# A change to a kernel

A Trainium2 kernel in raw Bass. Each change is traced through the code before it is run; then its result is given, and at the end why.

## The inputs

From the reference program:

~~~python
D_MODEL = 1024
BATCH = 1
SEQ = 512
DEPTH = 2
BLOCK = 128
A_WIDTH = D_MODEL // 2
A_HEAD_DIM = 64
A_HEADS = A_WIDTH // A_HEAD_DIM
A_KV_HEADS = A_HEADS // 4
WINDOW = 128
B_WIDTH = D_MODEL - A_WIDTH
SSM_GROUP = 16
SSM_GROUPS = B_WIDTH // SSM_GROUP
SSM_STATE = 64
DT_MIN = 0.001
DT_MAX = 0.1
C_WIDTH = D_MODEL
C_HEADS = A_HEADS
C_HEAD_DIM = C_WIDTH // C_HEADS
C_KV_HEADS = C_HEADS // 4
IDX_HEADS = 8
IDX_DIM = 64
TOPK_MAX = 256
NUM_BUCKETS = 32
REL_MAX_DIST = 1024
EPS = 1e-6
NEG_INF = -1e30
EVEN_SPLITS = (A_WIDTH, A_KV_HEADS * A_HEAD_DIM, A_KV_HEADS * A_HEAD_DIM, A_WIDTH, B_WIDTH, B_WIDTH)
ODD_SPLITS = (C_WIDTH, C_KV_HEADS * C_HEAD_DIM, C_KV_HEADS * C_HEAD_DIM, C_WIDTH,
              IDX_HEADS * IDX_DIM, IDX_DIM, IDX_HEADS)
N_EVEN = (DEPTH + 1) // 2
N_ODD = DEPTH // 2
HEAD_DIM = 64
N_HEADS_TOTAL = D_MODEL // HEAD_DIM
N_MEM_HEADS = 4
N_MIX_HEADS = N_HEADS_TOTAL - N_MEM_HEADS
D_MIX = N_MIX_HEADS * HEAD_DIM
MEM_TOKENS = 256
D_FF = 2816
def setup_inputs(seed=0):
    out = dict(first_inputs(seed))
    for name, value in second_inputs(seed + 1).items():
        if name != "x":
            out[name + "_2"] = value
    return out
def setup_inputs(seed=0):
    import zlib
    import numpy as np
    out = dict(_drawn_inputs(seed))
    spreads = {}
    factors = {'norm_g': 3.103,
     'ev_q_norm_g': 8.0,
     'ev_k_norm_g': 8.0,
     'ev_sinks': 4.864,
     'ev_ssm_log_dt': 3.827,
     'ev_ssm_a_re': 200.0,
     'ev_ssm_a_im': 3.757,
     'ev_ssm_b_re': 4.757,
     'ev_ssm_b_im': 4.728,
     'ev_ssm_c_re': 4.676,
     'ev_ssm_c_im': 4.864,
     'ev_glu_b': 8.0,
     'od_q_norm_g': 8.0,
     'od_k_norm_g': 8.0,
     'norm_mem_2': 4.65,
     'conv_b_2': 18.815,
     'norm_ffn_2': 3.645,
     'b_forget_2': 54.024}
    for name, (base, spread) in spreads.items():
        noise = np.random.default_rng([zlib.crc32(name.encode()), seed]).standard_normal(out[name].shape)
        drawn = base * np.exp(spread * noise) if base else spread * noise
        out[name] = __import__('jax').numpy.asarray(drawn.astype(out[name].dtype))
    for name, factor in factors.items():
        out[name] = (out[name] * factor).astype(out[name].dtype)
    return out
~~~

## The kernel

This version passes the check below. Parts that the changes do not touch are left out, as marked.

~~~python
import math
from contextlib import ExitStack
import numpy as np
import concourse.bass as bass
from concourse import mybir
F32 = mybir.dt.float32
F32R = mybir.dt.float32r
BF16 = mybir.dt.bfloat16
I32 = mybir.dt.int32
ALU = mybir.AluOpType
ACT = mybir.ActivationFunctionType
P = 128
S = 512
T = S // P
D = 1024
KD = D // P
EPS = 1e-6
NEG = -1e30
BIG = 3e38
MAGIC = 12582912.0
AH, AD, AKV = 8, 64, 2
CH, CD, CKV = 8, 128, 2
IH, ID = 8, 64
# ... lines 24 to 32 left out
BX = 640
C_NORM_G, C_MIX, C_MEM, C_FFN, C_GLU, C_SKIP, C_EQ, C_EK, C_OQ, C_OK = 0, 16, 32, 48, 64, 72, 76, 77, 78, 79
C_CONV = 80
C_COLS = C_CONV + 2 * 176
RAW, SPLIT, SLOT, PIECE = 2, 3, 2048, 512
class Signal:
    def __init__(self, ctx, nc, name):
        self.s = ctx.enter_context(nc.semaphore(name))
        self.base = 0
    def at(self, n):
        return self.base + n
    def passed(self, n):
        self.base += n
class Tally:
    def __init__(self, s, base):
        self.s, self.base = s, base
    def at(self, n):
        return self.base + n
class Weights:
    def __init__(self, ctx, nc):
        self.slots = []
        self.raw = ctx.enter_context(nc.sbuf_tensor("w_raw", [P, RAW, SLOT], F32))
        self.hi = ctx.enter_context(nc.sbuf_tensor("w_hi", [P, SPLIT, SLOT], F32R))
        self.lo = ctx.enter_context(nc.sbuf_tensor("w_lo", [P, SPLIT, SLOT], F32R))
        self.loaded = [ctx.enter_context(nc.semaphore(f"w_loaded{i}")) for i in range(RAW)]
        self.hi_done = ctx.enter_context(nc.semaphore("w_hi_done"))
        self.split_done = ctx.enter_context(nc.semaphore("w_split_done"))
        self.used = ctx.enter_context(nc.semaphore("w_used"))
        self.sent = 0
        self.cut = 0
        self.arrived = [0] * RAW
        self.need = []
    def add(self, kk, nn, pieces):
        self.slots.append((kk, nn, pieces))
        r = (len(self.slots) - 1) % RAW
        self.arrived[r] += 16 * len(pieces)
        self.need.append(self.arrived[r])
    def load(self, sp, until):
        for n in range(self.sent, min(len(self.slots), until + RAW + SPLIT)):
            kk, nn, pieces = self.slots[n]
            if n >= RAW:
                sp.wait_ge(self.split_done, n - RAW + 1)
            dst = self.raw[:, n % RAW, 0:kk * nn].rearrange("p (k n) -> p k n", k=kk)
            for c, src in pieces:
                sp.dma_start(dst[:, :, c:c + src.shape[2]], src).then_inc(self.loaded[n % RAW], 16)
            self.sent = n + 1
    def split(self, pool, until):
        for n in range(self.cut, min(len(self.slots), until + SPLIT)):
            kk, nn, _ = self.slots[n]
            size = kk * nn
            raw, hi, lo = self.raw[:, n % RAW, 0:size], self.hi[:, n % SPLIT, 0:size], self.lo[:, n % SPLIT, 0:size]
            pool.wait_ge(self.loaded[n % RAW], self.need[n])
            if n >= SPLIT:
                pool.wait_ge(self.used, n - SPLIT + 1)
            for c in range(0, size, PIECE):
                ins = pool.tensor_scalar(hi[:, c:min(c + PIECE, size)], raw[:, c:min(c + PIECE, size)], 1.0, 1.0, ALU.mult, ALU.mult)
            ins.then_inc(self.hi_done, 1)
            pool.wait_ge(self.hi_done, n + 1)
            for c in range(0, size, PIECE):
                ins = pool.tensor_tensor(lo[:, c:min(c + PIECE, size)], raw[:, c:min(c + PIECE, size)], hi[:, c:min(c + PIECE, size)].bitcast(F32), ALU.subtract)
            ins.then_inc(self.split_done, 1)
# ... lines 94 to 98 left out
def block_kernel(nc, t, out):
    ctx = ExitStack()
    with ctx:
        sb = lambda name, shape, dt=F32: ctx.enter_context(nc.sbuf_tensor(name, shape, dt))
        sig = lambda name: Signal(ctx, nc, name)
        W = Weights(ctx, nc)
        def tiles(w, k0, kk):
            return w[k0 * P:(k0 + kk) * P, :].rearrange("(k p) n -> p k n", p=P)
        def wide(w, c0, width, kd=KD):
            first = len(W.slots)
            for c in range(c0, c0 + width, 256):
                n = min(256, c0 + width - c)
                W.add(kd, n, [(0, tiles(w, 0, kd)[:, :, c:c + n])])
            return first
        def deep(w, k_first, k_tiles):
            first = len(W.slots)
            for half in range(2):
                for k in range(k_first, k_first + k_tiles, 4):
                    kk = min(4, k_first + k_tiles - k)
                    W.add(kk, 512, [(0, tiles(w, k, kk)[:, :, half * 512:half * 512 + 512])])
# ... lines 119 to 125 stand in the diff
        w_ev_v = wide(ev, AW + 128, 128)
        w_ev_ga = wide(ev, AW + 256, 512)
        w_ev_gb = wide(ev, AW + 256 + 1024, 512)
        w_glu = len(W.slots)
        for half in range(2):
# ... lines 131 to 133 left out
        w_od_qi = [wide(od, 2 * CW + 512, 256), 0]
# ... lines 135 to 137 left out
        w_od_qi[1] = wide(od, 2 * CW + 512 + 256, 256)
        w_od_k = wide(od, CW, 256)
        w_od_q = wide(od, 0, CW)
        w_od_v = wide(od, CW + 256, 256)
        w_od_gate = wide(od, CW + 512, CW)
        def deep_half(w, half, k_first, k_tiles):
            first = len(W.slots)
# ... lines 145 to 150 left out
        HALF = FC // 2
# ... lines 152 to 156 left out
        for layer in range(2):
# ... lines 158 to 170 left out
            for part in range(2):
                first = len(W.slots)
# ... lines 173 to 179 left out
        x_hi = sb("x_hi", [P, KD, S], F32R)
        x_lo = sb("x_lo", [P, KD, S], F32R)
        col = sb("col", [P, C_COLS])
        ident = sb("ident", [P, P])
        head_sum = sb("head_sum", [P, 2, 40])
        eps_col = sb("eps_col", [P, 1])
        pih_col = sb("pih_col", [P, 1])
        neg_sink = sb("neg_sink", [P, AH])
        seam_stat = sb("seam_stat", [P, 3, T])
        ps = ctx.enter_context(nc.psum_tensor("ps", [P, 8, 512], F32))
        bias_rows = nc.dram_tensor("bias_rows", [2, AH, BX], F32, kind="Internal")
        dve_link, act_link = sig("dve_link"), sig("act_link")
        def linker(eng, link):
            def run(ins):
                link.passed(1)
                ins.then_inc(link.s, 1)
                eng.wait_ge(link.s, link.base)
            return run
        def stage():
            return nc.Block()
        sem = lambda name: ctx.enter_context(nc.semaphore(name))
        counts = {}
        def tally(name, total):
            s, base = counts[name] if name in counts else (sem(name), 0)
            counts[name] = (s, base + total)
            return Tally(s, base)
# ... lines 206 to 212 left out
        class Out:
            def __init__(self, slots, groups, operand, banks, order=None):
                self.slots, self.groups, self.operand, self.banks = slots, groups, operand, banks
                natural = [k for k0, kk in groups for k in range(k0, k0 + kk)]
                self.order = (order or natural, natural)
                self.summed, self.added = tally("out_summed", 6), tally("out_added", 8)
            def part(self, pe, half, g, tile, ks=None):
                k0, kk = self.groups[g]
                hi, lo = W.parts(self.slots[half][g])
# ... lines 222 to 226 left out
            def add(self, dve, half, tile):
                if tile < T - 1:
                    dve.wait_ge(self.summed.s, self.summed.at(3 * half + tile + 1))
                else:
                    dve.wait_ge(W.used, self.slots[half][-1] + 1)
                hv = h[:, tile, half * 512:half * 512 + 512]
                dve.tensor_tensor(hv, hv, ps[:, self.banks[half][tile], :], ALU.add).then_inc(self.added.s, 1)
            def last_half(self, pe):
                n = len(self.groups)
                for g in range(n - 2):
                    pe.wait_ge(W.split_done, self.slots[1][g] + 1)
                    for tile in range(T):
                        mm = self.part(pe, 1, g, tile)
                    mm.then_inc(W.used, 1)
                pe.wait_ge(W.split_done, self.slots[1][-2] + 1)
                for tile in range(2):
                    self.part(pe, 1, n - 2, tile)
                pe.wait_ge(W.split_done, self.slots[1][-1] + 1)
            def last_tile(self, pe, tile):
                n = len(self.groups)
                for g in range(n - 1 if tile < 2 else n - 2, n):
                    mm = self.part(pe, 1, g, tile)
                    if tile == T - 1:
                        mm.then_inc(W.used, 1)
# ... lines 251 to 258 stand in the diff
                return ps[:, self.banks[k // 2], (k % 2) * 256:(k % 2) * 256 + 256]
            def x(self, v, k, half):
                return v[:, k, 256 * half:256 * half + 256]
            def turn(self, pe, tile):
                pe.wait_ge(self.scaled.s, self.scaled.at(tile + 1))
                for k in range(KD):
                    mm = pe.transpose(self.bank(k)[:, (tile % 2) * P:(tile % 2) * P + P], self.normed[:, tile % 2, k * P:(k + 1) * P],
                                      ident[:, :])
                    if tile % 2 == 1 and k % 2 == 1:
                        mm.then_inc(self.turned.s, 1)
            def begin(self, pe, slot, banks, half, n=P):
                hi, lo = W.parts(slot)
                for k in range(KD):
                    pe.wait_ge(self.x_ready.s, self.x_ready.at(KD * half + k + 1))
                    for j, bank in enumerate(banks):
                        mm = product(pe, ps[0:n, bank, 256 * half:256 * half + 256], [v[:, k, j * P:j * P + n] for v in (hi, lo)],
                                     [self.x(v, k, half) for v in (x_hi, x_lo)], k == 0, k == KD - 1, False)
                return mm
            def tensor(self, pe, first, banks, n=P):
                out_ = self.out
                out_.last_half(pe)
                for tile in range(T - 1):
                    out_.last_tile(pe, tile)
                self.turn(pe, 0)
# ... lines 283 to 292 stand in the diff
                self.turn(pe, 2)
                self.turn(pe, 3)
                pe.wait_ge(W.split_done, first + 2)
                self.begin(pe, first + 1, banks[2:], 0, n)
                self.begin(pe, first, banks[0:2], 1).then_inc(W.used, 1)
                self.begin(pe, first + 1, banks[2:], 1, n).then_inc(W.used, 1)
            def preload(self, act):
                linker(act, act_link)(act.activation(seam_stat[:, 0, 0:1], eps_col[:, 0:1], ACT.Sqrt))
            def scalar(self, act):
# ... lines 302 to 311 stand in the diff
                    act.activation(seam_stat[:, 1, tile:tile + 1], seam_stat[:, 0, tile:tile + 1], ACT.Sqrt, scale=1.0 / D,
                                   bias=eps_col[:, 0:1]).then_inc(self.rooted.s, 1)
                    act.wait_ge(self.inverted.s, self.inverted.at(tile + 1))
                    act.activation(normed[:, tile % 2, :], h[:, tile, :], ACT.Copy,
                                   scale=seam_stat[:, 2, tile:tile + 1]).then_inc(self.scaled.s, 1)
                def hi(half):
                    for k in range(4, KD):
                        act.wait_ge(self.turned.s, self.turned.at(4 * half + k // 2 + 1))
                        act.activation(self.x(x_hi, k, half), self.bank(k), ACT.Copy,
                                       scale=col[:, self.gain + k:self.gain + k + 1]).then_inc(self.hi_ready.s, 1)
                for tile in range(3):
                    scaled(tile)
                hi(0)
                scaled(3)
                hi(1)
            def vector(self, dve):
                link = linker(dve, dve_link)
                def inverse(tile):
                    dve.wait_ge(self.rooted.s, self.rooted.at(tile + 1))
                    dve.reciprocal(seam_stat[:, 2, tile:tile + 1], seam_stat[:, 1, tile:tile + 1]).then_inc(self.inverted.s, 1)
                def low(k, half):
                    if k >= 4:
                        dve.wait_ge(self.hi_ready.s, self.hi_ready.at(4 * half + (2 if k < 6 else 4)))
                    gain = col[:, self.gain + k:self.gain + k + 1]
                    dve.scalar_tensor_tensor(self.x(x_lo, k, half), self.bank(k), gain, self.x(x_hi, k, half).bitcast(F32),
                                             ALU.mult, ALU.subtract).then_inc(self.x_ready.s, 1)
                def high_low(k, half):
                    dve.wait_ge(self.turned.s, self.turned.at(4 * half + k // 2 + 1))
# ... lines 340 to 347 stand in the diff
                add(2)
                high_low(0, 0)
                high_low(1, 0)
                inverse(2)
                high_low(2, 0)
                high_low(3, 0)
                low(4, 0)
                low(5, 0)
# ... lines 356 to 361 stand in the diff
                for k in range(4, KD):
                    low(k, 1)
        class EvenLayer:
            Q = 4
            C = S // Q
            N = 4 * T
            def __init__(self):
                self.at = at_a
                place = at_a
                self.normed = place("a_normed", 30, [P, 2, D])
                self.q, self.k = place("a_q", 0, [P, 4, S]), place("a_k", 8, [P, 2, S])
                self.v = place("a_v", 12, [P, T, 2 * AD])
# ... lines 374 to 396 left out
                self.neg, self.brow = place("neg_rows", 2.75, [AH, 2, BX]), place("brow", 7.75, [AH, 2, BX])
                self.ident_in, self.cols_in, self.ssm_in, self.bc_in, self.rel_in, self.sink_in = (
                    sem("a_" + n) for n in ("ident_in", "cols_in", "ssm_in", "bc_in", "rel_in", "sink_in"))
                self.time_in, self.sum_in, self.eps_ready, self.zeroed, self.bias_made, self.brow_ready, self.rows_stored = (
                    sem("a_" + n) for n in ("time_in", "sum_in", "eps_ready", "zeroed", "bias_made", "brow_ready", "rows_stored"))
                self.window_in, self.h_in, self.sin_asked, self.sin_ready, self.b_ready, self.b_spread = (
                    sem("a_" + n) for n in ("window_in", "h_in", "sin_asked", "sin_ready", "b_ready", "b_spread"))
                self.c_ready, self.c_spread, self.turns_ready, self.table_ready, self.t_made, self.t_ready = (
                    sem("a_" + n) for n in ("c_ready", "c_spread", "turns_ready", "table_ready", "t_made", "t_ready"))
                self.v_made, self.v_first, self.v_free, self.X_ready, self.y_made, self.y_ready, self.gelu_done = (
                    sem("a_" + n) for n in ("v_made", "v_first", "v_free", "X_ready", "y_made", "y_ready", "gelu_done"))
                self.split_y, self.block_done, self.evacuated, self.squared, self.sq_summed, self.root_ready = (
                    sem("a_" + n) for n in ("split_y", "block_done", "evacuated", "squared", "sq_summed", "root_ready"))
                self.inv_ready, self.spread, self.spread_free, self.scored, self.logged, self.expd = (
                    sem("a_" + n) for n in ("inv_ready", "spread", "spread_free", "scored", "logged", "expd"))
                self.scaled, self.turned, self.copied, self.summed, self.freed, self.glu_summed = (
                    sem("a_" + n) for n in ("scaled", "turned", "copied", "summed", "freed", "glu_summed"))
# ... lines 414 to 424 stand in the diff
                for i, (slot, j) in enumerate(rest):
                    b.append((slot, j, i % 3))
                for i in range(4):
                    b.append((w_ev_gb + i // 2, i % 2, 7 - 2 * (i % 2)))
                self.units = b
                def operand(k):
                    if k < 4:
                        return self.att_hi[:, k, :], self.att_lo[:, k, :]
                    return x_hi[:, k, :], x_lo[:, k, :]
# ... lines 434 to 438 left out
                slot = self.units[m][0]
                return slot != "t" and all(u[0] != slot for u in self.units[m + 1:])
            def told(self, m):
                return sum(not self.ends(i) for i in range(4, m + 1))
# ... lines 443 to 453 stand in the diff
                W.load(sp, w_ev_q)
                sp.wait_ge(self.rows_stored, 32)
                sp.wait_ge(self.t_ready, 1)
                sp.wait_ge(self.turns_ready, 4)
                sp.dma_start(self.window[:, :, :], bass.AP(bias_rows, AH * BX + 1, [[1, P], [BX, AH], [1, 2 * P]])).then_inc(self.window_in, 16)
                W.load(sp, w_ev_ga)
# ... lines 460 to 462 left out
            def load_tables(self, act):
                for dst, src, arrival in ((self.rel[:, :], "rel_bias", self.rel_in), (self.bucket[:, :], "c_bucket", self.rel_in),
                                          (self.neg[:, :, :], "c_neg_rows", self.rel_in), (ident[:, :], "c_ident", self.ident_in),
                                          (col[:, :], "l_cols", self.cols_in), (self.raw[:, :, :], "l_ssm", self.ssm_in)):
                    act.dma_start(dst, t[src]).then_inc(arrival, 16)
            def load_more(self, sp):
# ... lines 469 to 471 left out
                sp.dma_start(neg_sink[:, :], t["ev_sinks"].to_broadcast([P, AH])).then_inc(self.sink_in, 16)
# ... lines 473 to 476 left out
            def tensor(self, pe):
                def dense(m):
                    slot, j, bank = self.units[m]
# ... lines 480 to 492 left out
                    hi, lo = W.parts(slot)
# ... lines 494 to 544 left out
                def sq_sum(i):
                    pe.wait_ge(self.squared, i + 1)
                    c0 = 20 - 2 * i
                    pe.matmul(ps[0:12, 3, :], head_sum[:, 0, c0:c0 + 12], self.sq[:, i % 2, :], start=i == 0, stop=i == 5).then_inc(self.sq_summed, 1)
                def spread(i):
# ... lines 550 to 553 left out
                    for e in range(2):
                        row = ident[:, 2 * i + e:2 * i + e + 1].to_broadcast([P, 64])
                        mm = pe.matmul(ps[64 * e:64 * e + 64, 3 + 4 * (i % 2), :], row, self.inv[:, :], start=True, stop=True)
                    mm.then_inc(self.spread, 1)
                pe.wait_ge(self.rel_in, 48)
# ... lines 559 to 566 stand in the diff
                sq_sum(0)
                sq_sum(1)
                for m in range(8, 13):
                    dense(m)
                sq_sum(2)
# ... lines 572 to 592 left out
            def dense_part(self, pe, m, k0, k1):
                slot, j, bank = self.units[m]
                hi, lo = W.parts(slot)
# ... lines 596 to 598 left out
                if k1 == KD:
                    mm.then_inc(W.used if self.ends(m) else self.block_done, 1)
            def keys(self, qb):
                return max(qb - 1, 0), qb + 1
            def attend(self, pe):
# ... lines 604 to 615 left out
                def turn(s):
# ... lines 617 to 638 left out
                def gated(n):
# ... lines 640 to 649 left out
                    hi, lo = W.parts(slot)
# ... lines 651 to 654 left out
                out_ = self.out
                scores(0)
                for s in range(self.N):
# ... lines 658 to 660 left out
                    if s < 8:
                        m = 23 + s // 2
                        if s % 2 == 0:
                            slot, j, bank = self.units[m]
# ... lines 665 to 689 left out
                pe.wait_ge(W.split_done, out_.slots[0][1] + 1)
                for k in range(4, KD):
                    pe.wait_ge(self.joined, k - 3)
                    for tile in range(T):
                        mm = out_.part(pe, 0, 1, tile, (k,))
                        if k == KD - 1:
                            mm.then_inc(out_.summed.s if tile < T - 1 else W.used, 1)
            def scalar(self, act):
                link = linker(act, act_link)
                def evacuate(m, dst, func=ACT.Copy):
                    slot, j, bank = self.units[m]
                    if m < 4:
                        act.wait_ge(W.used, slot + 1)
                    elif self.ends(m):
                        act.wait_ge(W.used, slot + 1)
                    else:
                        act.wait_ge(self.block_done, self.told(m))
                    act.activation(dst, ps[:, bank, :], func).then_inc(self.evacuated, 1)
                def square(i, x):
# ... lines 709 to 711 left out
                    act.activation(self.sq[:, i % 2, :], x, ACT.Square).then_inc(self.squared, 1)
                def tables(k):
                    act.wait_ge(self.turns_ready, k + 1)
                    act.activation(self.cs[:, 1, k, :], self.cs[:, 0, k, :], ACT.Sin, scale=6.283185)
                    link(act.activation(self.cs[:, 0, k, :], self.cs[:, 0, k, :], ACT.Abs))
                    act.activation(self.cs[:, 0, k, :], self.cs[:, 0, k, :], ACT.Sin, scale=-6.283185,
                                   bias=pih_col[:, 0:1]).then_inc(self.table_ready, 1)
                def spread(dst, src, done):
                    for g in range(2):
                        r = slice(64 * g, 64 * g + 64)
                        act.activation(dst[r, :, :].rearrange("p a (j g h) -> p a j g h", g=2, h=GH)[:, :, :, g, :],
                                       src[r, :, :].rearrange("p a (j h) -> p a j h", h=GH), ACT.Copy).then_inc(done, 1)
# ... lines 724 to 731 stand in the diff
                by_chunk = lambda x: x.rearrange("p (c s) -> p s c", s=self.Q)
                for m in range(4):
                    slot, j, bank = self.units[m]
                    act.wait_ge(W.used, slot + 1)
                    act.activation(self.u[:, m, :].rearrange("p (s c) -> p s c", s=self.Q), by_chunk(ps[:, bank, :]),
                                   ACT.Copy).then_inc(self.evacuated, 1)
# ... lines 738 to 777 left out
            def soft(self, act):
# ... lines 779 to 798 left out
                def gate(m):
                    slot, j, bank = self.units[m]
# ... lines 801 to 804 left out
                    act.activation(self.gb[:, m - 23, :], ps[:, bank, :], ACT.Copy).then_inc(self.evacuated, 1)
                def glu(n):
                    half, i = divmod(n, 4)
                    if i == 3:
                        act.wait_ge(W.used, w_glu + half + 1)
# ... lines 810 to 812 left out
                    act.activation(dst[:, i, :], ps[:, 7 - 2 * (n % 2), :], ACT.Identity,
                                   bias=col[:, C_GLU + n:C_GLU + n + 1]).then_inc(self.glu_ready, 1)
# ... lines 815 to 830 left out
                    act.activation(self.gat[:, i, :], self.gat[:, i, :], ACT.Sigmoid).then_inc(self.gates_ready, 1)
                for i in range(4):
                    act.activation(self.gb[:, i, :], self.gb[:, i, :], ACT.Silu).then_inc(self.gates_ready, 1)
            def vector(self, dve):
                link = linker(dve, dve_link)
# ... lines 836 to 848 stand in the diff
                def exp_parts(z, power, frac, tmp):
                    ts(tmp, z, -87.0, 88.0, ALU.max, ALU.min)
                    ts(power, tmp, 1.0 / math.log(2), MAGIC, ALU.mult, ALU.add)
                    ts(power, power, -MAGIC, None, ALU.add, ALU.bypass)
                    link(dve.scalar_tensor_tensor(tmp, power, -0.693359375, tmp, ALU.mult, ALU.add))
                    link(dve.scalar_tensor_tensor(tmp, power, 2.12194440e-4, tmp, ALU.mult, ALU.add))
                    ts(frac, tmp, 1.0 / 9, 1.0, ALU.mult, ALU.add)
                    for k in range(8, 1, -1):
                        tt(frac, frac, tmp, ALU.mult)
                        ts(frac, frac, 1.0 / k, 1.0, ALU.mult, ALU.add)
                    tt(frac, frac, tmp, ALU.mult)
# ... lines 860 to 866 stand in the diff
                tt(r(4), r(1), r(2), ALU.mult)
                tt(r(4), r(4), r(1), ALU.add)
                tt(r(5), a_re, r(4), ALU.mult)
                exp_parts(r(5), r(6), r(7), r(3))
# ... lines 871 to 877 left out
                tt(par[:, 1, :], r(10), r(11), ALU.subtract)
# ... lines 879 to 882 left out
                link(dve.reciprocal(r(17), r(17)))
# ... lines 884 to 933 left out
                def chunk_states(k):
# ... lines 935 to 950 left out
                    for src, dst in ((t0, t1), (t2, t0)):
                        for b in range(4):
                            j = 4 * k + b
                            ins = dve.tensor_tensor_scan(by_j(dst)[:, b, :], par[:, 6, j:j + 1].to_broadcast([P, self.C]), by_j(src)[:, b, :],
# ... lines 955 to 958 left out
                    X = self.X[:, k % 2, :, :]
# ... lines 960 to 969 left out
                def head_scale(i):
                    x = self.q[:, i, :] if i < 4 else self.k[:, i - 4, :]
                    gain = C_EQ if i < 4 else C_EK
# ... lines 973 to 988 left out
            def weigh(self, dve):
                link = linker(dve, dve_link)
                def logits(s):
# ... lines 992 to 994 left out
                    for e in range(2):
# ... lines 996 to 999 left out
                        dve.tensor_tensor_reduce(out=self.L[:, u, 0:w], in0=ps[:, e, 0:w], in1=self.window[:, hd, w - 1::-1],
                                                 scale=-AD ** -0.5, scalar=neg_sink[:, hd:hd + 1], op0=ALU.add, op1=ALU.min,
                                                 accum_out=self.stat[:, u, 0:1]).then_inc(self.logged, 1)
                def scaled(s):
# ... lines 1004 to 1063 left out
        def at(name, kb, shape, dt=F32):
            return at_a(name, 10 + kb, shape, dt)
        class OddLayer:
# ... lines 1067 to 1076 left out
            def __init__(self, seam, out_):
# ... lines 1078 to 1121 left out
            def scores_of(self, qb):
                first = (qb - 1) * (qb + 2) // 2
# ... lines 1124 to 1136 left out
            def tensor(self, pe):
                def dense(m, k0=0, k1=KD):
                    slot, j, bank = self.units[m]
                    if k0 == 0:
                        used = [i for i in range(m) if self.units[i][2] == bank]
# ... lines 1142 to 1145 left out
                    hi, lo = W.parts(slot)
# ... lines 1147 to 1210 left out
            def attend(self, pe):
# ... lines 1212 to 1224 left out
                def turn(u):
                    _, qb = self.steps[u]
                    pe.wait_ge(self.scaled, u + 1)
                    if u >= 2:
                        pe.wait_ge(self.copied, u - 1)
                    for i in range(qb + 1):
                        mm = pe.transpose(ps[:, 4 + u % 2, i * P:(i + 1) * P], self.L[:, u % 4, i * P:(i + 1) * P], ident[:, :])
                    mm.then_inc(self.turned, 1)
# ... lines 1233 to 1242 left out
                out_ = self.out
# ... lines 1244 to 1273 left out
            def scalar(self, act):
                def done(m):
                    slot, j, bank = self.units[m]
# ... lines 1277 to 1306 left out
                act.activation(self.wi[:, :, :], ps[:, 3, 0:T * IH].rearrange("p (t c) -> p t c", t=T), ACT.Copy,
                               scale=(IH * ID) ** -0.5).then_inc(self.wi_ready, 1)
# ... lines 1309 to 1414 left out
                def scaled(u):
                    _, qb = self.steps[u]
                    w = (qb + 1) * P
                    x = self.stat[:, u % 4, :]
                    dve.wait_ge(self.expd, u + 1)
                    link(dve.reciprocal(x[:, 2:3], x[:, 1:2]))
                    dve.tensor_scalar(self.L[:, u % 4, 0:w], self.L[:, u % 4, 0:w], x[:, 2:3], None, ALU.mult).then_inc(self.scaled, 1)
# ... lines 1422 to 1444 left out
        HALF = FC // 2
# ... lines 1446 to 1449 left out
        normed = at("normed", 48, [P, 2, D])
        class Memory:
            def __init__(self, X, Y, open_):
                self.X, self.Y, self.open = X, Y, open_
                self.tiles = at("mem", 32, [P, 2, D])
                self.hi = [at(f"m_hi{l}", 16 * l, [P, KD, MT], F32R) for l in range(2)]
                self.lo = [at(f"m_lo{l}", 16 * l + 8, [P, KD, MT], F32R) for l in range(2)]
                self.arrived = (sem("mem_in0"), sem("mem_in1"))
                self.rooted, self.inverted, self.scaled = sem("mem_rooted"), sem("mem_inverted"), sem("mem_scaled")
                self.turned, self.hi_ready, self.ready = sem("mem_turned"), sem("mem_hi"), sem("mem_x")
                self.block_done, self.evacuated = sem("mem_block"), sem("mem_evacuated")
            def bank(self, k):
                return ps[:, self.Y[k // 2], (k % 2) * MT:(k % 2) * MT + MT]
# ... lines 1463 to 1520 left out
            def vector(self, dve):
                link = linker(dve, dve_link)
                for l in range(2):
                    for k in range(KD):
                        if l == 1 or k < 4:
                            dve.wait_ge(self.turned, k // 2 + 1)
                            link(dve.tensor_scalar(self.hi[l][:, k, :], self.bank(k), self.gain(l, k), None, ALU.mult))
                        else:
                            dve.wait_ge(self.hi_ready, 2 if k < 6 else 4)
                        dve.scalar_tensor_tensor(self.lo[l][:, k, :], self.bank(k), self.gain(l, k), self.hi[l][:, k, :].bitcast(F32),
                                                 ALU.mult, ALU.subtract).then_inc(self.ready, 1)
# ... lines 1532 to 1820 left out
                def scaled(s):
                    _, p, qb = self.steps[s]
                    w = self.keys(p, qb) * P
                    for e in range(2):
                        u = (2 * s + e) % 4
                        dve.wait_ge(self.expd.s, self.expd.at(2 * s + e + 1))
                        link(dve.reciprocal(self.stat[:, u, 2:3], self.stat[:, u, 1:2]))
                        dve.tensor_scalar(self.L[:, u, 0:w], self.L[:, u, 0:w], self.stat[:, u, 2:3], None, ALU.mult).then_inc(self.scaled.s, 1)
# ... lines 1829 to 1918 left out
            def tensor(self, pe):
                for u in range(2, HALF):
                    self.up(pe, u)
                self.down(pe, 0, 0)
                self.down(pe, 0, 1)
                for u in range(HALF, 2 * HALF):
                    self.up(pe, u)
                self.down(pe, 1, 0)
                pe.wait_ge(self.freed.s, self.freed.at(2 * HALF))
# ... lines 1928 to 1978 left out
            def __init__(self, out_, gain_free):
                self.out, self.gain_free = out_, gain_free
                self.gain, self.res = at("final_gain", 72, [P, D]), at("res", 56, [P, T, D])
                self.gain_in, self.rooted, self.ready, self.stored = (sem(n) for n in ("gain_in", "final_rooted", "res_ready", "y_stored"))
            def load(self, sp):
                sp.wait_ge(self.gain_free.s, self.gain_free.at(2 * Mixer.N))
                src = t["norm_final_2"].rearrange("(a d) -> a d", a=1).to_broadcast([P, D])
                sp.dma_start(self.gain[:, :], src).then_inc(self.gain_in, 16)
# ... lines 1987 to 1995 left out
            def tensor(self, pe):
                self.out.last_half(pe)
                for tile in range(T):
                    self.out.last_tile(pe, tile)
            def scalar(self, act):
                link = linker(act, act_link)
                link(act.activation(seam_stat[:, 0, 0:1], eps_col[:, 0:1], ACT.Sqrt))
                for tile in range(T):
                    act.wait_ge(self.out.added.s, self.out.added.at(4 + tile + 1))
                    link(act.activation(self.res[:, tile, :], h[:, tile, :], ACT.Square, accum_out=seam_stat[:, 0, tile:tile + 1]))
                    act.activation(seam_stat[:, 1, tile:tile + 1], seam_stat[:, 0, tile:tile + 1], ACT.Sqrt, scale=1.0 / D,
                                   bias=eps_col[:, 0:1]).then_inc(self.rooted, 1)
# ... lines 2008 to 2101 left out
    neg = np.zeros((AH, 2, BX), f)
# ... lines 2103 to 2150 left out
~~~

## The check

Each version is built for the chip and then run in the instruction-level simulator with its race detector on. The run must end, and the outputs must be finite and agree with the reference within bounds. A version can fail by a data race, a semaphore race, a deadlock, NaN or inf, wrong values, a read of memory that it has not written, or a refusal by the build. The simulator fills memory that was never written with NaN and refuses most reads of bytes that still belong to an earlier tile. The race detector takes semaphore waits and drains, with what follows from them, as order. Queue order serves between TensorE's matmuls and transposes, except in the row-tile case below; on another engine it does not order a compute instruction's write after an earlier compute instruction's read, whatever the distance. It also counts as data races, when nothing orders them, two engines on one PSUM bank and 32-partition quadrant, reads included; two matmuls from different row tiles of one tiling mode into one bank and quadrant; and two Pool instructions in which different Q7 cores both read or both write the same 16 partitions, the cores being counted from each operand's start partition. A wait on an engine's compute instruction covers its earlier compute instructions. Most reads of SBUF or PSUM bytes last written under another tensor's name are refused, padding included.

## Change 1, to the kernel above

~~~diff
--- before.py
+++ after.py
@@ -119,7 +119,8 @@
             return first
         ev, od, fox, dil = t["ev_w_in"][0], t["od_w_in"][0], t["w_in_fox_2"][0], t["w_in_dil_2"][0]
         AW, CW, FW = AH * AD, CH * CD, FH * FD
-        w_ev_u = wide(ev, AW + 256 + 512, 512)
+        u0 = AW + 256 + 512
+        w_ev_u = [wide(ev, u0, 128), wide(ev, u0 + 128, 128), wide(ev, u0 + 256, 256)]
         w_ev_q = wide(ev, 0, AW)
         w_ev_k = len(W.slots)
         W.add(KD, 4 * AD, [(64 * i, tiles(ev, 0, KD)[:, :, AW + 64 * (i // 2):AW + 64 * (i // 2) + 64]) for i in range(4)])
@@ -251,8 +252,8 @@
                 if tile < T - 1:
                     mm.then_inc(self.summed.s, 1)
         class Seam:
-            def __init__(self, out_, gain, banks, normed, arrived=None):
-                self.out, self.gain, self.banks, self.normed, self.arrived = out_, gain, banks, normed, arrived
+            def __init__(self, out_, gain, banks, normed):
+                self.out, self.gain, self.banks, self.normed = out_, gain, banks, normed
                 self.rooted, self.inverted, self.scaled = tally("norm_rooted", T), tally("norm_inverted", T), tally("norm_scaled", T)
                 self.turned, self.hi_ready, self.x_ready = tally("norm_turned", 8), tally("norm_hi", 8), tally("norm_x", 2 * KD)
             def bank(self, k):
@@ -283,10 +284,6 @@
                 self.turn(pe, 1)
                 out_.last_tile(pe, T - 1)
                 self.begin_both(pe, first, banks, n)
-            def begin_all(self, pe, first, banks):
-                self.turn(pe, 0)
-                self.turn(pe, 1)
-                self.begin_both(pe, first, banks)
             def begin_both(self, pe, first, banks, n=P):
                 pe.wait_ge(W.split_done, first + 1)
                 self.begin(pe, first, banks[0:2], 0)
@@ -302,10 +299,7 @@
                 link = linker(act, act_link)
                 normed = self.normed
                 def scaled(tile):
-                    if self.out is None:
-                        act.wait_ge(self.arrived[tile], 16)
-                    else:
-                        act.wait_ge(self.out.added.s, self.out.added.at(4 + tile + 1))
+                    act.wait_ge(self.out.added.s, self.out.added.at(4 + tile + 1))
                     if tile >= 2:
                         act.wait_ge(self.turned.s, self.turned.at(4 if tile == 3 else 1))
                     link(act.activation(normed[:, tile % 2, :], h[:, tile, :], ACT.Square, accum_out=seam_stat[:, 0, tile:tile + 1]))
@@ -340,8 +334,7 @@
                     link(dve.tensor_scalar(self.x(x_hi, k, half), self.bank(k), col[:, self.gain + k:self.gain + k + 1], None, ALU.mult))
                     low(k, half)
                 def add(tile):
-                    if self.out is not None:
-                        self.out.add(dve, 1, tile)
+                    self.out.add(dve, 1, tile)
                 for tile in range(2):
                     add(tile)
                     inverse(tile)
@@ -356,6 +349,101 @@
                 add(3)
                 low(6, 0)
                 low(7, 0)
+                inverse(3)
+                for k in range(4):
+                    high_low(k, 1)
+                for k in range(4, KD):
+                    low(k, 1)
+        class Entry(Seam):
+            def __init__(self, gain, banks, normed, arrived):
+                Seam.__init__(self, None, gain, banks, normed)
+                self.arrived, self.second_squared, self.second_scaled = arrived, sem("entry_squared"), sem("entry_scaled")
+            def turn(self, pe, tile):
+                if tile == 1:
+                    pe.wait_ge(self.second_scaled, 1)
+                else:
+                    pe.wait_ge(self.scaled.s, self.scaled.at(max(tile, 1)))
+                for k in range(KD):
+                    mm = pe.transpose(self.bank(k)[:, (tile % 2) * P:(tile % 2) * P + P], self.normed[:, tile % 2, k * P:(k + 1) * P],
+                                      ident[:, :])
+                    if tile % 2 == 1 and k % 2 == 1:
+                        mm.then_inc(self.turned.s, 1)
+            def tensor(self, pe, banks_free):
+                self.turn(pe, 0)
+                self.turn(pe, 1)
+                for i in range(2):
+                    pe.wait_ge(W.split_done, w_ev_u[i] + 1)
+                    self.begin(pe, w_ev_u[i], (4 + i,), 0)
+                self.turn(pe, 2)
+                self.turn(pe, 3)
+                pe.wait_ge(W.split_done, w_ev_u[2] + 1)
+                pe.wait_ge(banks_free, 1)
+                self.begin(pe, w_ev_u[2], (6, 7), 0)
+                for i in range(2):
+                    self.begin(pe, w_ev_u[i], (4 + i,), 1).then_inc(W.used, 1)
+                self.begin(pe, w_ev_u[2], (6, 7), 1).then_inc(W.used, 1)
+            def scalar(self, act, cols_in):
+                link = linker(act, act_link)
+                def squared(tile):
+                    act.wait_ge(self.arrived[tile], 16)
+                    if tile >= 2:
+                        act.wait_ge(self.turned.s, self.turned.at(4 if tile == 3 else 1))
+                    link(act.activation(self.normed[:, tile % 2, :], h[:, tile, :], ACT.Square, accum_out=seam_stat[:, 0, tile:tile + 1]))
+                def rooted(tile):
+                    act.activation(seam_stat[:, 1, tile:tile + 1], seam_stat[:, 0, tile:tile + 1], ACT.Sqrt, scale=1.0 / D,
+                                   bias=eps_col[:, 0:1]).then_inc(self.rooted.s, 1)
+                def scaled(tile):
+                    act.wait_ge(self.inverted.s, self.inverted.at(tile + 1))
+                    act.activation(self.normed[:, tile % 2, :], h[:, tile, :], ACT.Copy,
+                                   scale=seam_stat[:, 2, tile:tile + 1]).then_inc(self.scaled.s, 1)
+                def hi(half):
+                    for k in range(4, KD):
+                        act.wait_ge(self.turned.s, self.turned.at(4 * half + k // 2 + 1))
+                        act.activation(self.x(x_hi, k, half), self.bank(k), ACT.Copy,
+                                       scale=col[:, self.gain + k:self.gain + k + 1]).then_inc(self.hi_ready.s, 1)
+                squared(0)
+                rooted(0)
+                act.wait_ge(self.second_squared, 1)
+                rooted(1)
+                scaled(0)
+                act.wait_ge(cols_in, 16)
+                hi(0)
+                for tile in (2, 3):
+                    squared(tile)
+                    rooted(tile)
+                    scaled(tile)
+                hi(1)
+            def vector(self, dve, cols_in, between):
+                link = linker(dve, dve_link)
+                def inverse(tile):
+                    dve.wait_ge(self.rooted.s, self.rooted.at(tile + 1))
+                    dve.reciprocal(seam_stat[:, 2, tile:tile + 1], seam_stat[:, 1, tile:tile + 1]).then_inc(self.inverted.s, 1)
+                def low(k, half):
+                    if k >= 4:
+                        dve.wait_ge(self.hi_ready.s, self.hi_ready.at(4 * half + (2 if k < 6 else 4)))
+                    gain = col[:, self.gain + k:self.gain + k + 1]
+                    dve.scalar_tensor_tensor(self.x(x_lo, k, half), self.bank(k), gain, self.x(x_hi, k, half).bitcast(F32),
+                                             ALU.mult, ALU.subtract).then_inc(self.x_ready.s, 1)
+                def high_low(k, half):
+                    dve.wait_ge(self.turned.s, self.turned.at(4 * half + k // 2 + 1))
+                    link(dve.tensor_scalar(self.x(x_hi, k, half), self.bank(k), col[:, self.gain + k:self.gain + k + 1], None, ALU.mult))
+                    low(k, half)
+                dve.wait_ge(self.arrived[1], 16)
+                second = self.normed[:, 1, :]
+                dve.tensor_tensor_reduce(out=second, in0=h[:, 1, :], in1=h[:, 1, :], scale=1.0, scalar=0.0, op0=ALU.mult, op1=ALU.add,
+                                         accum_out=seam_stat[:, 0, 1:2]).then_inc(self.second_squared, 1)
+                inverse(0)
+                inverse(1)
+                dve.wait_ge(self.inverted.s, self.inverted.at(2))
+                dve.wait_ge(self.second_squared, 1)
+                dve.tensor_scalar(second, h[:, 1, :], seam_stat[:, 2, 1:2], None, ALU.mult).then_inc(self.second_scaled, 1)
+                dve.wait_ge(cols_in, 16)
+                for k in range(4):
+                    high_low(k, 0)
+                for k in range(4, KD):
+                    low(k, 0)
+                inverse(2)
+                between()
                 inverse(3)
                 for k in range(4):
                     high_low(k, 1)
@@ -414,11 +502,10 @@
                 self.glu_ready, self.gates_ready, self.joined = (
                     sem("a_" + n) for n in ("glu_ready", "gates_ready", "joined"))
                 self.x_in = [sem(f"a_x_in{i}") for i in range(T)]
-                self.first = Seam(None, C_NORM_G, (0, 1, 2, 3), self.normed, self.x_in)
+                self.first = Entry(C_NORM_G, (0, 1, 2, 3), self.normed, self.x_in)
                 b = []
-                for slot in range(2):
-                    for j in range(2):
-                        b.append((w_ev_u + slot, j, 4 + 2 * slot + j))
+                for i, (slot, j) in enumerate(((w_ev_u[0], 0), (w_ev_u[1], 0), (w_ev_u[2], 0), (w_ev_u[2], 1))):
+                    b.append((slot, j, 4 + i))
                 rest = [(w_ev_q, 0), (w_ev_q, 1), (w_ev_q + 1, 0), (w_ev_q + 1, 1), ("t", 0), ("t", 1), ("t", 2), ("t", 3), (w_ev_k, 0),
                         ("t", 4), ("t", 5), ("t", 6), ("t", 7), (w_ev_k, 1), (w_ev_v, 0),
                         (w_ev_ga, 0), (w_ev_ga, 1), (w_ev_ga + 1, 0), (w_ev_ga + 1, 1)]
@@ -443,11 +530,10 @@
             def sync(self, sp):
                 for i in range(2):
                     sp.dma_start(h[:, i, :], t["x"][0][i * P:(i + 1) * P, :]).then_inc(self.x_in[i], 16)
-                W.load(sp, -RAW - SPLIT + 1)
+                W.load(sp, -RAW - SPLIT + 2)
                 for i in range(2, T):
                     sp.dma_start(h[:, i, :], t["x"][0][i * P:(i + 1) * P, :]).then_inc(self.x_in[i], 16)
                 self.load_more(sp)
-                W.load(sp, -RAW - SPLIT + 2)
                 sp.wait_ge(self.brow_ready, 1)
                 for a in range(2):
                     sp.dma_start(bias_rows[a, :, :], self.brow[:, a, :]).then_inc(self.rows_stored, 16)
@@ -559,8 +645,7 @@
                 pe.matmul(ps[0:AH, 6, :], self.rel[:, :], self.bucket[:, 0:512], start=True, stop=True)
                 pe.matmul(ps[0:AH, 7, 0:BX - 512], self.rel[:, :], self.bucket[:, 512:BX], start=True, stop=True).then_inc(self.bias_made, 1)
                 pe.wait_ge(self.ident_in, 16)
-                pe.wait_ge(self.brow_ready, 1)
-                self.first.begin_all(pe, w_ev_u, (4, 5, 6, 7))
+                self.first.tensor(pe, self.brow_ready)
                 for m in range(4, 8):
                     dense(m)
                 pe.wait_ge(self.sum_in, 16)
@@ -724,8 +809,7 @@
                 self.load_tables(act)
                 act.wait_ge(self.eps_ready, 1)
                 self.first.preload(act)
-                act.wait_ge(self.cols_in, 16)
-                self.first.scalar(act)
+                self.first.scalar(act, self.cols_in)
                 act.wait_ge(self.sin_asked, 1)
                 act.activation(self.R[:, 12, :], self.R[:, 11, :], ACT.Sin, scale=6.283185)
                 act.activation(self.R[:, 13, :], self.R[:, 11, :], ACT.Sin, scale=3.1415925).then_inc(self.sin_ready, 1)
@@ -836,13 +920,14 @@
                 R, par = self.R, self.par
                 dve.memset(eps_col[:, :], EPS).then_inc(self.eps_ready, 1)
                 dve.memset(pih_col[:, :], math.pi / 2)
-                dve.wait_ge(self.rel_in, 48)
-                dve.wait_ge(self.bias_made, 1)
-                for a, root in enumerate((CD ** 0.5, AD ** 0.5)):
-                    dve.scalar_tensor_tensor(self.brow[:, a, 0:512], ps[0:AH, 6, :], root, self.neg[:, a, 0:512], ALU.mult, ALU.add)
-                    ins = dve.scalar_tensor_tensor(self.brow[:, a, 512:BX], ps[0:AH, 7, 0:BX - 512], root, self.neg[:, a, 512:BX],
-                                                   ALU.mult, ALU.add)
-                ins.then_inc(self.brow_ready, 1)
+                def bias_tables():
+                    dve.wait_ge(self.rel_in, 48)
+                    dve.wait_ge(self.bias_made, 1)
+                    for a, root in enumerate((CD ** 0.5, AD ** 0.5)):
+                        dve.scalar_tensor_tensor(self.brow[:, a, 0:512], ps[0:AH, 6, :], root, self.neg[:, a, 0:512], ALU.mult, ALU.add)
+                        ins = dve.scalar_tensor_tensor(self.brow[:, a, 512:BX], ps[0:AH, 7, 0:BX - 512], root, self.neg[:, a, 512:BX],
+                                                       ALU.mult, ALU.add)
+                    ins.then_inc(self.brow_ready, 1)
                 tt = lambda o, a, x, op: link(dve.tensor_tensor(o, a, x, op))
                 ts = lambda o, a, s1, s2, op0, op1: link(dve.tensor_scalar(o, a, s1, s2, op0, op1))
                 r = lambda i: R[:, i, :]
@@ -860,7 +945,7 @@
                     ts(self.RI[:, :], power, 127.0, None, ALU.add, ALU.bypass)
                     ts(self.RI[:, :], self.RI[:, :], 23, None, ALU.logical_shift_left, ALU.bypass)
                     link(dve.tensor_copy(power, self.RI[:, :].bitcast(F32)))
-                self.first.vector(dve)
+                self.first.vector(dve, self.cols_in, bias_tables)
                 dt, a_re, a_im = (self.raw[:, i, :] for i in range(3))
                 dve.wait_ge(self.ssm_in, 16)
                 exp_parts(dt, r(1), r(2), r(3))
~~~

### Trace

1. The hunks, in order.
- `w_ev_u` becomes three weight slots: 128, 128 and 256 columns; all later slot numbers rise by one.
- `Seam.__init__` loses `arrived`; `begin_all` goes; `scaled` and `add` lose their `out is None` branches.
- New `Entry(Seam)`: own `turn`, `tensor`, `scalar`, `vector`; semaphores `entry_squared`, `entry_scaled`; touches `normed`, `seam_stat`, `x_hi`, `x_lo`, banks 0-7.
- `self.first` is an `Entry`; `units[0..3]` map to the new slots, banks 4-7.
- `sync`: the first `W.load` sends two slots; the second call goes.
- TensorE: the `brow_ready` wait moves into `Entry.tensor`.
- ScalarE: the `cols_in` wait moves into `Entry.scalar`.
- VectorE: the `brow` block becomes `bias_tables`, run as `between()`.

2. Slots. `w_ev_u` is added first, so it is [0, 1, 2], sizes 1024, 1024, 2048 words, within `SLOT`. `W.load(sp, -3)` runs to `min(len, 2)`: slots 0 and 1, no wait since `n >= RAW` fails. Slot 2 is sent by `W.load(sp, w_ev_q)`, after `sp.wait_ge(self.split_done, 1)`. `W.used` rises in the order 0, 1, 2, so `act.wait_ge(W.used, slot + 1)` gives 1, 2, 3, 3 for banks 4, 5, 6, 7, each after that bank's half-1 `begin`. Lists subscripted as `w_ev_u[i]` are used consistently in the printed lines; the Pool call to `W.split` is left out.

3. Can the moved `bias_tables` close a cycle? SP stops at `sp.wait_ge(self.brow_ready, 1)` before slot 2. `brow_ready` now needs VectorE to pass: `arrived[1]`, `inverse(0)`, `inverse(1)`, `cols_in`, `high_low(0..3, 0)` (turned 1, 2), `low(4..7, 0)` (hi_ready 2, 4), `inverse(2)` (rooted 3), then `rel_in`, `bias_made`. ScalarE order is squared(0), rooted(0), rooted(1), scaled(0), hi(0), squared(2), rooted(2): turned 1..4 come from `turn(1)`, which needs `second_scaled` and `scaled` 1, both reachable. `x_in[2]` is sent before SP's wait. `bias_made` comes from TensorE's first matmuls. None of these needs slot 2, so `brow_ready` fires and slot 2 follows.

4. TensorE after that. `begin(0, (4,), 0)` waits x_ready 1..8, produced before `inverse(2)`. `turn(2)` waits `scaled.at(2)`: increments are tile 0 gives 1, tile 2 gives 2, tile 3 gives 3, and `max(tile, 1)` yields 1, 2, 3 for tiles 0, 2, 3. scaled(3) needs inverted 4, from `inverse(3)` after `between()`, which needs rooted 4; squared(3) waits turned 4, already met. No cycle in these lines.

5. The count of `norm_scaled`. `Entry.__init__` calls `Seam.__init__`, which reserves `tally("norm_scaled", T)`, so `counts` becomes base + 4. `tally` hands the same semaphore to every `Seam`. In the old code `scaled(tile)` ran for four tiles, four increments, matching T. In `Entry.scalar`, `scaled` runs for tiles 0, 2, 3 only; tile 1 increments `second_scaled`. The semaphore ends the entry at 3. The other tallies agree: rooted 4, inverted 4, turned 4 + 4 = 8, hi_ready 8, x_ready 16.

6. Follow it to the next `Seam`, base 4 with the entry first at base 0. `Seam.turn` waits `self.scaled.at(tile + 1)`: 5, 6, 7, 8. ScalarE's increments give 4, 5, 6, 7. `turn(pe, 0)` needs 5, met after scaled(1). `turn(pe, 1)` needs 6, which needs scaled(2). scaled(2) begins with `act.wait_ge(self.turned.s, self.turned.at(4 if tile == 3 else 1))`, turned 9, incremented only inside `turn` for `tile % 2 == 1`, after its wait for 6. It also waits `added.at(7)`, from `add(2)`, reachable. TensorE waits on ScalarE and ScalarE waits on TensorE: a cycle on every schedule. Every later `Seam` carries the same offset; the lines building them are left out, but `Seam.tensor` and the `Out` branch remain for them. If the entry were built later than another `Seam`, its own base would be unreachable, which hangs as well.

7. Could a race be met earlier? Tile 1 on VectorE: `tensor_tensor_reduce` writes `normed[:, 1]` and `seam_stat[:, 0, 1:2]` after `arrived[1]`. `preload` writes `seam_stat[:, 0, 0:1]`, another column. `rooted(1)` reads column 1 after `act.wait_ge(self.second_squared, 1)`. The overwrite of `second` follows `dve.wait_ge(self.second_squared, 1)`, and the scalar `seam_stat[:, 2, 1:2]` follows `inverted.at(2)`, a self wait; the Trainium skill, "VectorE: DVE Perf Modes", says a same-engine read after write needs such a semaphore, and it is present. All operands are fp32 SBUF from partition 0, and the instruction form appears in `weigh`.

8. `normed` reuse. scaled(0) overwrites squared(0), which was linked. squared(2) writes `normed[:, 0]`, read by `turn(0)`; turned 1 comes from a transpose of `turn(1)`, covering earlier TensorE instructions. squared(3) writes `normed[:, 1]` after turned 4, the last transpose of `turn(1)`, which itself followed `second_scaled`. Closed by those two waits.

9. Banks 0-3 in half 0. Bank k//2 holds k pairs. VectorE reads banks 0, 1 after turned 1, 2, each the last write to that bank in `turn(1)`. ScalarE reads bank 2 (k 4, 5) after turned 3 and bank 3 after turned 4. VectorE `low(4)`, `low(5)` read bank 2 after hi_ready 2, while ScalarE is on bank 3; `low(6)`, `low(7)` after hi_ready 4. `turn(2)` rewrites banks 0-3 after `begin` waited x_ready 8, which covers VectorE's reads and, through hi_ready 4, ScalarE's. Half 1 repeats with turned 5..8 and hi_ready 6, 8. No two engines share a bank unordered.

10. Banks 6, 7. The bias matmuls write them, `bias_tables` reads them after `bias_made`, and `begin(w_ev_u[2], (6, 7), 0)` follows `pe.wait_ge(banks_free, 1)`, the increment on the last of the four reads, covering the earlier ones. Banks 4, 5 are written without that wait and `bias_tables` does not touch them. `col` is read by `hi` and `high_low` only after each engine's `cols_in` wait.

11. Accumulation. Each bank takes half 0 as a complete group before half 1 starts at other columns; the Trainium skill, "PSUM — Partial Sum Buffer", says a first matmul clears bits, not data, so half 0 survives. With n = P and j = 0, `v[:, k, 0:128]` fits the 128-column slots; `W.parts` is left out.

12. Weighing. The entry stage itself traces clean for races, counts and bank use. The one fault found is `norm_scaled` ending at 3 against a reserved 4, which makes the next `Seam`'s `turn(pe, 1)` and scaled(2) wait on each other on every schedule. The offset makes waits later, not earlier, so no race precedes it. An aliasing fault in the placement of `brow` and `neg` remains merely possible. The forecast is a deadlock at the first seam after the even layer.

Verdict before the run: it deadlocks (chance of passing: 3 in 100).

### Result

The version deadlocked.

~~~text
DeadlockException: Deadlock detected!
simulate(): machine quiescent with 64 timeline(s) still parked — deadlock:
  core 0 I-12361: parked on SemWait { wait: SyncWait { sync_type: semaphore, id: 167, ant_name: Some("norm_turned"), wait_mode: sem_ge_imm, wait_value: Some(9), wait_reg: None }, receive_overhead_ns: 8 }
  core 0 I-14662: parked on SemWait { wait: SyncWait { sync_type: semaphore, id: 167, ant_name: Some("norm_turned"), wait_mode: sem_ge_imm, wait_value: Some(9), wait_reg: None }, receive_overhead_ns: 7 }
[cut]
~~~

## Trying a fix

Steps 5 and 6 found this: both printed waits, `norm_turned` at 9, fit the next seam's `turned.at(1)`; the rest is cut. The repair must hand the next `Seam` a `norm_scaled` base of 3, set where `Entry` reserves it, since tile 1 rightly uses `second_scaled`.

~~~diff
--- before.py
+++ after.py
@@ -358,4 +358,5 @@
             def __init__(self, gain, banks, normed, arrived):
                 Seam.__init__(self, None, gain, banks, normed)
+                counts["norm_scaled"] = (self.scaled.s, self.scaled.base + T - 1)
                 self.arrived, self.second_squared, self.second_scaled = arrived, sem("entry_squared"), sem("entry_scaled")
             def turn(self, pe, tile):
~~~

The entry raises `norm_scaled` three times and now reserves three, so the next seam's `turn` for tiles 0 and 1 waits for 4 and 5, exactly what its `scaled` gives. The entry's own waits stay at 1, 2 and 3. Later seams keep their four each. The new base would be wrong only if left-out code reads this tally otherwise. The remaining risk is a race or a slot fault in later stages that the deadlock hid, which seems small. Chance of passing: 88 in 100.

The patched version passed the check.

The run confirms that reserving three for the entry ends the hang and that no fault of the later stages shows in the simulator; the patched version was not run on a chip. The patch cures the fault: it corrects only the next base of `norm_scaled`, adds no wait and gives up no part of the change. Another place to mend is the reservation in `Seam.__init__`, if its total for `norm_scaled` were passed in.

## Why change 1 failed

The rule comes from the code: `tally(name, total)` gives every `Seam` the same semaphore and advances the next base by `total`, so `total` must equal the increments issued. Before the change the first `Seam` scaled all four tiles, matching T. A chip would hang too (not run): the cycle is in the wait values, and the Trainium skill, "Debugging Trainium Hangs", lists unsatisfiable semaphore waits as a cause of hangs.

The trace in hindsight. Steps 5 and 6 decided it. One detail of step 6 is false: `scaled(2)` begins with the wait on `self.out.added.at(4 + tile + 1)`, and the `turned` wait comes second; the cycle is the same. Step 6 rested on left-out lines for the build order; the value 9 settles that the `norm_turned` base was 8, with the entry built first. Step 2 assumed that the partly left-out `load_more` sends no slot, and step 11 rested on the left-out `W.parts`. The patched version keeps those lines and the `brow` and `neg` placement doubted in step 12, and its pass shows no fault there in the simulator.

To carry over. When a change alters how many increments a user of a shared, running-base semaphore issues, recount them against the reserved total. Then run the next user's waits with the resulting base: too few increments can make them hang, and too many can let them pass early.
